# A change to a kernel

A Trainium2 kernel in Tile. Each change is traced through the code before it is run; then its result is given, and at the end why.

## The inputs

From the reference program:

~~~python
D_MODEL = 1024
BATCH = 1
SEQ = 512
DEPTH = 1
HEAD_DIM = 64
A_HEADS = 8
DIL_PATTERNS = ((128, 1), (512, 4), (2048, 16))
DIL_BLOCK = 128
B_HEADS = 8
B_KV_HEADS = 2
B_GROUP = B_HEADS // B_KV_HEADS
CMP_LEN = 32
CMP_STRIDE = 16
CMP_HIDDEN = 128
SEL_BLOCK = 64
SEL_TOPN = 16
SEL_Q_CHUNK = 64
CMP_OVERLAP = (1.0, 2.0, 2.0, 2.0, 1.0)
WIN_LEN = 512
WIN_BLOCK = 128
N_BRANCH = 3
REL_BUCKETS = 32
REL_MAX_DIST = 2048
N_HEADS_TOTAL = A_HEADS + B_HEADS
FFN_HIDDEN = ((-(-8 * D_MODEL // 3)) + 255) // 256 * 256
RMS_EPS = 1e-6
A_WIDTH = A_HEADS * HEAD_DIM
B_WIDTH = B_HEADS * HEAD_DIM
KV_WIDTH = B_KV_HEADS * HEAD_DIM
GATE_WIDTH = B_HEADS * N_BRANCH
IN_SPLITS = (A_WIDTH, A_WIDTH, A_WIDTH, B_WIDTH, KV_WIDTH, KV_WIDTH, KV_WIDTH, KV_WIDTH, KV_WIDTH, KV_WIDTH, GATE_WIDTH)
IN_WIDTH = sum(IN_SPLITS)
SCALE = HEAD_DIM ** -0.5
kernel_name = "hybrid_dilated_nsa_layer"
_drawn_inputs = setup_inputs
def setup_inputs(seed: int = 0) -> dict:
    key = jax.random.key(seed)
    ks = jax.random.split(key, 18)
    f32 = jnp.float32
    nrm = lambda k, shape, scale: jax.random.normal(k, shape, f32) * scale
    return {
        "x": nrm(ks[0], (BATCH, SEQ, D_MODEL), 1.0),
        "norm1_g": 1.0 + nrm(ks[1], (DEPTH, D_MODEL), 0.02),
        "w_in": nrm(ks[2], (DEPTH, D_MODEL, IN_WIDTH), D_MODEL ** -0.5),
        "rel_bias": nrm(ks[3], (REL_BUCKETS, N_HEADS_TOTAL), 0.1),
        "cmp_pos": nrm(ks[4], (DEPTH, CMP_LEN, HEAD_DIM), 0.2),
        "cmp_k_w1": nrm(ks[5], (DEPTH, CMP_LEN, HEAD_DIM, CMP_HIDDEN), (CMP_LEN * HEAD_DIM) ** -0.5),
        "cmp_k_b1": nrm(ks[6], (DEPTH, CMP_HIDDEN), 0.02),
        "cmp_k_w2": nrm(ks[7], (DEPTH, CMP_HIDDEN, HEAD_DIM), CMP_HIDDEN ** -0.5),
        "cmp_v_w1": nrm(ks[8], (DEPTH, CMP_LEN, HEAD_DIM, CMP_HIDDEN), (CMP_LEN * HEAD_DIM) ** -0.5),
        "cmp_v_b1": nrm(ks[9], (DEPTH, CMP_HIDDEN), 0.02),
        "cmp_v_w2": nrm(ks[10], (DEPTH, CMP_HIDDEN, HEAD_DIM), CMP_HIDDEN ** -0.5),
        "w_out": nrm(ks[11], (DEPTH, A_WIDTH + B_WIDTH, D_MODEL), (A_WIDTH + B_WIDTH) ** -0.5),
        "norm2_g": 1.0 + nrm(ks[12], (DEPTH, D_MODEL), 0.02),
        "w_gate": nrm(ks[13], (DEPTH, D_MODEL, FFN_HIDDEN), D_MODEL ** -0.5),
        "w_up": nrm(ks[14], (DEPTH, D_MODEL, FFN_HIDDEN), D_MODEL ** -0.5),
        "w_down": nrm(ks[15], (DEPTH, FFN_HIDDEN, D_MODEL), FFN_HIDDEN ** -0.5),
        "norm_f_g": 1.0 + nrm(ks[16], (D_MODEL,), 0.02),
    }
def setup_inputs(seed=0):
    import zlib
    import numpy as np
    out = dict(_drawn_inputs(seed))
    spreads = {}
    factors = {'norm1_g': 8.0,
     'rel_bias': 4.379,
     'cmp_k_b1': 8.0,
     'cmp_v_b1': 46.999,
     'norm2_g': 3.979,
     'norm_f_g': 8.154}
    for name, (base, spread) in spreads.items():
        noise = np.random.default_rng([zlib.crc32(name.encode()), seed]).standard_normal(out[name].shape)
        drawn = base * np.exp(spread * noise) if base else spread * noise
        out[name] = jnp.asarray(drawn.astype(out[name].dtype))
    for name, factor in factors.items():
        out[name] = (out[name] * factor).astype(out[name].dtype)
    return out
~~~

## The kernel

This version passes the check below.

~~~python
import math
from contextlib import ExitStack
import numpy as np
import concourse.bass as bass
import concourse.tile as tile
from concourse import mybir
from concourse.masks import make_identity
from concourse._compat import with_exitstack
F32 = mybir.dt.float32
F32R = mybir.dt.float32r
AF = mybir.ActivationFunctionType
ALU = mybir.AluOpType
P = 128
S = 512
D = 1024
NT = S // P
KT = D // P
DH = 64
NA = 8
NBH = 8
NPAIR = 4
NCMP = 32
CSTRIDE = 16
FFN = 2816
NJ = FFN // P
EPS = 1e-6
BIG = 1e30
TW = 640
WC = 512
RB = 32
LAST = 4
DELAY = 3
ORDER = [('a', 0), ('a', 1), ('b', 0), ('a', 2), ('b', 1), ('b', 2), ('a', 3), ('b', 3)]
BANKS = {"S": 2, "PT": 3, "O": 1, "proj": 2}
BUFS = {"w_raw": 3, "w_hl": 5, "pf": 2, "P": 2, "T": 2, "mf": 1, "oc": 1, "g": 2, "h1": 4, "pair": 1, "raw2": 4, "hl2": 2, "xe": 2, "xf": 1, "q": 6, "y": 2}
ENG = {"0": "apav", "ob": "ap", "s": "vvvp", "w": "avap", "m": "vp", "o0": "av", "b0": "vpvp", "v0": "vv", "r0":
    "avav", "c0": "vp", "o1": "vv", "q1": "vpap", "k1": "apvp", "b1": "vpap", "v1": "av", "r1": "apap", "c1": "ap",
    "o2": "vv", "q2": "apap", "k2": "vvap", "b2": "vvap", "o3": "ap", "q3": "avvv", "k3": "vpav", "b3": "vpav", "o4":
    "vp", "o5": "ap", "o6": "vp", "o7": "vp", "gu": "avav", "h": "vav",
    "d": "av", "t": "aavavaaa", "c": "v"}
MISC = {"qh": "a", "ql": "v", "kh": "a", "kl": "v", "mh": "a", "ml": "p", "rl": "v", "l0": "v", "l1": "v", "l2":
    "v", "l3": "v", "tr": "v", "tq": "v", "tk": "v", "tb": "v", "ts": "p", "tw": "v", "fh": "v", "oa": "v"}
PLAN = ("r0 b0 A00 r1 A01 c0 q1 k1 s c1 A10 w A11 v1 q2 v0 m B00s C0 B00w B01s k2 B01w b1 A20 A21 C1 b2 B10s "
        "B10w B11s o2 B11w b3 C2 B20s o1 B20w o6 B21s k3 q3 o4 B21w o3 A30 A31 C3 o7 o5 B30s o0 B30w B31s "
        "B31w")
@with_exitstack
def tile_hybrid_layer(ctx: ExitStack, tc: tile.TileContext, xT, w_qk0, w_t, w_av, w_vb, w_o, w_gu, w_d,
                      rel, pos2, cw1, cb1, cw2, gT, gf_row, oh, cmask, out):
    nc = tc.nc
    PS = bass.MemoryType.PSUM
    const = ctx.enter_context(tc.tile_pool(name="const", bufs=1))
    act = ctx.enter_context(tc.tile_pool(name="act", bufs=1))
    ws = ctx.enter_context(tc.tile_pool(name="ws", bufs=2))
    psum = ctx.enter_context(tc.tile_pool(name="psum", bufs=2, space=PS))
    dram = ctx.enter_context(tc.tile_pool(name="dram", bufs=1, space=bass.MemoryType.DRAM))
    def bank(tag):
        return psum.tile([P, 512], F32, name=tag, bufs=BANKS[tag])
    engines = {"a": nc.scalar, "v": nc.vector, "p": nc.gpsimd}
    def copy(e, out, in_):
        if e == "a":
            nc.scalar.copy(out, in_)
        else:
            engines[e].tensor_copy(out, in_)
    def tt(e, out, in0, in1, op):
        engines[e].tensor_tensor(out=out, in0=in0, in1=in1, op=op)
    def split(src, n, hi, lo):
        raw = ws.tile([P, WC], F32, name="w_raw", bufs=BUFS["w_raw"])
        nc.sync.dma_start(raw[:, :n], src)
        w = ws.tile([P, 2, WC], F32R, name="w_hl", bufs=BUFS["w_hl"])
        copy(hi, w[:, 0, :n], raw[:, :n])
        engines[lo].tensor_tensor(out=w[:, 1, :n], in0=raw[:, :n], in1=w[:, 0, :n].bitcast(F32), op=ALU.subtract)
        return w
    def mm3(ps, w, sl, xh, xl, first, last, skip=False):
        nc.tensor.matmul(ps, w[:, 0, sl], xh, start=first, stop=False, skip_group_check=skip)
        nc.tensor.matmul(ps, w[:, 0, sl], xl, start=False, stop=False, skip_group_check=skip)
        nc.tensor.matmul(ps, w[:, 1, sl], xh, start=False, stop=last, skip_group_check=skip)
    def mm3x(ps, xh, xl, w, sl, first, last):
        nc.tensor.matmul(ps, xh, w[:, 0, sl], start=first, stop=False)
        nc.tensor.matmul(ps, xh, w[:, 1, sl], start=False, stop=False)
        nc.tensor.matmul(ps, xl, w[:, 0, sl], start=False, stop=last)
    ident = const.tile([P, P], F32, name="ident")
    make_identity(nc, ident)
    ones = const.tile([P, P], F32, name="ones")
    nc.vector.memset(ones, 1.0)
    ii = const.tile([P, 64], F32, name="ii")
    nc.vector.tensor_tensor(out=ii, in0=ident[:, 0:64], in1=ident[:, 64:128], op=ALU.add)
    g_sb = const.tile([P, 2, KT], F32, name="g_sb")
    nc.sync.dma_start(g_sb, gT.rearrange("p (a k) -> p a k", a=2))
    cb_sb = const.tile([P, 2], F32, name="cb_sb")
    cw2_sb = const.tile([P, 3, DH], F32, name="cw2_sb")
    pos_sb = const.tile([P, 2, CSTRIDE], F32, name="pos_sb")
    cm_sb = const.tile([P, NT, NCMP], F32, name="cm_sb")
    rstd_t = const.tile([P, NT], F32, name="rstd_t")
    nrstd_t = const.tile([P, NT], F32, name="nrstd_t")
    gates = const.tile([P, NT, 24], F32, name="gates")
    nv = const.tile([P, NT], F32, name="nv")
    nt = const.tile([P, NT], F32, name="nt")
    def rsqrt_rows(parts, dst, pt):
        for t in range(NT):
            for n, a in enumerate(parts):
                nc.tensor.matmul(pt[:, t:t + 1], a[:, t * P:(t + 1) * P], ones[:, 0:1], start=n == 0,
                                 stop=n == len(parts) - 1)
        nc.vector.tensor_scalar(nv, pt[:, :NT], 1.0 / D, EPS, op0=ALU.mult, op1=ALU.add)
        nc.scalar.activation(nt, nv, AF.Sqrt)
        nc.vector.reciprocal(dst, nt)
        nc.vector.tensor_tensor(out=nt, in0=dst, in1=dst, op=ALU.mult)
        nc.vector.tensor_tensor(out=nt, in0=nt, in1=nv, op=ALU.mult)
        nc.vector.tensor_scalar(nt, nt, -0.5, 1.5, op0=ALU.mult, op1=ALU.add)
        nc.vector.tensor_tensor(out=dst, in0=dst, in1=nt, op=ALU.mult)
    def spread(rt, diag, ps):
        nc.vector.tensor_tensor(out=diag.rearrange("p (t c) -> p t c", t=NT),
                                in0=ident[:, None, :].to_broadcast([P, NT, P]),
                                in1=rt[:, :, None].to_broadcast([P, NT, P]), op=ALU.mult)
        nc.tensor.matmul(ps, ones, diag, start=True, stop=True)
        return ps
    ph1 = ExitStack()
    at = ph1.enter_context(tc.tile_pool(name="attn", bufs=2))
    rel_sb = const.tile([33, 16], F32, name="rel_sb")
    nc.sync.dma_start(rel_sb[0:32], rel)
    nc.vector.memset(rel_sb[32:33], 1.0)
    oh_sb = at.tile([33, 2, TW], F32, name="PTh")
    nc.sync.dma_start(oh_sb, oh.rearrange("b (a v) -> b a v", a=2))
    gd = dram.tile([16, RB, TW], F32, name="gd")
    gs = at.tile([16, 2, TW], F32, name="PTl")
    g1 = dram.tile([16, TW], F32, name="gh")
    warm = bank("S")
    for _ in range(12):
        nc.tensor.matmul(warm[:, :P], ones, ones, start=True, stop=True)
    for a in range(2):
        for c in range(2):
            pg = bank("proj")
            nc.tensor.matmul(pg[:16, :TW // 2], rel_sb, oh_sb[:, a, c * TW // 2:(c + 1) * TW // 2],
                             start=True, stop=True)
            nc.vector.tensor_copy(gs[:, a, c * TW // 2:(c + 1) * TW // 2], pg[:16, :TW // 2])
    nc.sync.dma_start(g1[0:8], gs[0:8, 0])
    nc.sync.dma_start(g1[8:16], gs[8:16, 1])
    xh = at.tile([P, KT, S], F32R, name="xh", bufs=1)
    xl = at.tile([P, KT, S], F32R, name="xl", bufs=1)
    acc = at.tile([P, S], F32, name="oc", bufs=BUFS["oc"])
    va = at.tile([P, NT, NA, P], F32R, name="va", bufs=1)
    vb = at.tile([P, NT, 4, P], F32R, name="vb", bufs=1)
    stat, ps_q, ps_k = bank("PT"), bank("PT"), bank("PT")
    ps_v = [bank("O"), bank("proj"), bank("proj"), bank("S")]
    wv = {}
    R1 = at.tile([P, S], F32, name="R1", bufs=1)
    def load(kt):
        xr = at.tile([P, S], F32, name="Qb", bufs=2)
        nc.sync.dma_start(xr, xT[kt * P:(kt + 1) * P, :])
        nc.scalar.activation(xh[:, kt], xr, AF.Copy, scale=g_sb[:, 0, kt:kt + 1])
        nc.vector.scalar_tensor_tensor(out=xl[:, kt], in0=xr, scalar=g_sb[:, 0, kt:kt + 1],
                                       in1=xh[:, kt].bitcast(F32), op0=ALU.mult, op1=ALU.subtract)
        wv[kt] = split(w_qk0[kt], 256, *ENG["0"][:2]), split(w_av[kt], 512, *ENG["0"][2:])
        if kt == 0:
            nc.scalar.activation(acc, xr, AF.Square)
        else:
            sq = at.tile([P, S], F32, name="PTh")
            nc.scalar.activation(sq, xr, AF.Square)
            nc.gpsimd.tensor_tensor(out=acc, in0=acc, in1=sq, op=ALU.add)
    def project_0(kt):
        for n, ps in enumerate((ps_q, ps_k)):
            mm3(ps, wv[kt][0], slice(n * P, (n + 1) * P), xh[:, kt], xl[:, kt], kt == 0, kt == KT - 1)
        for t in range(NT):
            tk = slice(t * P, (t + 1) * P)
            mm3x(ps_v[t], xh[:, kt, tk], xl[:, kt, tk], wv[kt][1], slice(0, 512), kt == 0, kt == KT - 1)
    for kt in range(KT):
        load(kt)
        if kt > 1:
            project_0(kt - 2)
    rsqrt_rows([acc], rstd_t, stat)
    nc.vector.tensor_scalar(nrstd_t, rstd_t, -1.0, None, op0=ALU.mult)
    diag = at.tile([P, S], F32, name="PTl")
    spread(rstd_t, diag, stat)
    nc.scalar.copy(R1, stat)
    project_0(KT - 2)
    project_0(KT - 1)
    def lay_bias(h):
        nc.sync.dma_start(gd[h:h + 1], g1[h:h + 1][:, None, :].to_broadcast([1, RB, TW]))
    def bias_table(h):
        t = at.tile([P, S], F32, name="T", bufs=BUFS["T"])
        for r in range(0, P, RB):
            ap = bass.AP(tensor=gd.tensor, offset=gd.offset + h * RB * TW + 127 - r, ap=[[TW - 1, RB], [1, S]])
            nc.sync.dma_start(t[r:r + RB], ap)
        return t
    def proj_t(i, tok):
        ps = bank("proj")
        for c in range(2):
            w = split(w_t[i, :, c * 512:(c + 1) * 512], 512, *ENG[tok][2 * c:2 * c + 2])
            for k in range(4):
                kt = 4 * c + k
                mm3(ps, w, slice(k * P, (k + 1) * P), xh[:, kt], xl[:, kt], kt == 0, kt == KT - 1)
        return ps
    def scaled(ps, scale, e="v"):
        f = at.tile([P, S], F32, name="pf", bufs=BUFS["pf"])
        if e == "v":
            nc.vector.scalar_tensor_tensor(out=f, in0=ps, scalar=scale, in1=R1, op0=ALU.mult, op1=ALU.mult)
        else:
            nc.scalar.activation(f, ps, AF.Copy, scale=scale)
            tt(e, f, f, R1, ALU.mult)
        return f
    def split_pair(f, hi, lo):
        n = at.tile([P, 2, S], F32R, name="pair", bufs=BUFS["pair"])
        copy(hi, n[:, 0], f)
        tt(lo, n[:, 1], f, n[:, 0].bitcast(F32), ALU.subtract)
        return n
    def place(dst, row, slot, n, s, part):
        nc.sync.dma_start(dst[row:row + 64, slot].bitcast(F32), n[64 * s:64 * s + 64, part].bitcast(F32))
    def make_q(ps, tag, bufs=1, e="v"):
        f = scaled(ps, -0.125, e)
        q = at.tile([P, 2, S], F32R, name=tag, bufs=bufs)
        n = split_pair(f, MISC["qh"], MISC["ql"])
        for s in range(2):
            place(q, 64 * s, s, n, s, 0)
            place(q, 64 - 64 * s, s, n, s, 1)
        return q
    KL = [at.tile([P, 2, S], F32R, name="KL%d" % n, bufs=1) for n in range(3)]
    for kl in KL:
        nc.gpsimd.memset(kl[64:128, 0].bitcast(F32), 0.0)
        nc.gpsimd.memset(kl[0:64, 1].bitcast(F32), 0.0)
    def make_k(ps, tag, which, bufs=1, e="v"):
        f = scaled(ps, 1.0, e)
        kd = at.tile([P, 2, S], F32R, name="KD" + tag, bufs=bufs)
        kl = KL[which]
        n = split_pair(f, MISC["kh"], MISC["kl"])
        for s in range(2):
            for row in (0, 64):
                place(kd, row, s, n, s, 0)
            place(kl, 64 * s, s, n, s, 1)
        return kd, kl
    def make_v(dst, ps, t):
        n = dst.shape[1]
        src = ps[:, :n * DH].rearrange("p (h d) -> p h d", d=DH)
        nc.scalar.activation(dst[:, :, 0:DH], src, AF.Copy, scale=rstd_t[:, t:t + 1])
        nc.vector.scalar_tensor_tensor(out=dst[:, :, DH:P], in0=src, scalar=rstd_t[:, t:t + 1],
                                       in1=dst[:, :, 0:DH].bitcast(F32), op0=ALU.mult, op1=ALU.subtract)
    def make_vb(t, ps):
        make_v(vb[:, t], ps, t)
        nc.scalar.activation(gates[:, t], ps[:, 256:280], AF.Exp, scale=nrstd_t[:, t:t + 1])
        nc.vector.tensor_scalar(gates[:, t], gates[:, t], 1.0, None, op0=ALU.add)
    def project_vb(ts, tok):
        tiles = [bank("proj") for _ in ts]
        for kt in range(KT):
            w = split(w_vb[kt], 280, *ENG[tok][:2])
            for t, ps in zip(ts, tiles):
                tk = slice(t * P, (t + 1) * P)
                mm3x(ps[:, :280], xh[:, kt, tk], xl[:, kt, tk], w, slice(0, 280), kt == 0, kt == KT - 1)
        for t, ps in zip(ts, tiles):
            make_vb(t, ps)
    mix2 = [[act.tile([P, KT // 2, S], F32R, name="act%d%d" % (x, c)) for c in range(2)] for x in range(2)]
    mixh, mixl = [[m[ft // 4][:, ft % 4] for ft in range(KT)] for m in mix2]
    PO = [0, 128, 384, 768]
    def attend(q, s, kd, kl, ks, T, v, o, gate, first, last):
        den = at.tile([P, NT], F32, name="den", bufs=4)
        mn = at.tile([P, NT], F32, name="mn", bufs=4)
        p = at.tile([P, 1280], F32, name="P", bufs=BUFS["P"])
        for group in ((3,), (2, 0), (1,)):
            sc = bank("S")
            for t in group:
                w = (t + 1) * P
                tk = slice(t * P, (t + 1) * P)
                sv = sc[:, S - w:] if t else sc[:, :w]
                nc.tensor.matmul(sv, q[:, s, tk], kd[:, ks, :w], start=True, stop=False)
                nc.tensor.matmul(sv, q[:, s, tk], kl[:, ks, :w], start=False, stop=True)
            for t in group:
                w = (t + 1) * P
                pp = p[:, PO[t]:PO[t] + w]
                sv = sc[:, S - w:] if t else sc[:, :w]
                nc.vector.tensor_tensor_reduce(out=pp, in0=sv, in1=T[:, S - w:], op0=ALU.add, op1=ALU.min,
                                               scale=1.0, scalar=3e38, accum_out=mn[:, t:t + 1])
                nc.scalar.activation(pp, pp, AF.Exp, bias=mn[:, t:t + 1], scale=-1.0, accum_out=den[:, t:t + 1])
        if gate is not None:
            nc.vector.scalar_tensor_tensor(out=den, in0=den, scalar=1e-30, in1=gates[:, :, gate], op0=ALU.max,
                                           op1=ALU.mult)
        nc.vector.reciprocal(den, den)
        ph = at.tile([P, 1664], F32R, name="PTh")
        pl = at.tile([P, 1664], F32R, name="PTl")
        for group in ((3,), (2, 0), (1,)):
            pt = bank("PT")
            for t in group:
                w = (t + 1) * P
                pp = p[:, PO[t]:PO[t] + w]
                nc.gpsimd.tensor_scalar(pp, pp, den[:, t:t + 1], 1.0, op0=ALU.mult, op1=ALU.mult)
                pv = pt[:, S - w:] if t else pt[:, :w]
                for kb in range(t + 1):
                    nc.tensor.transpose(pv[:, kb * P:(kb + 1) * P], pp[:, kb * P:(kb + 1) * P], ident)
            for t in group:
                w = (t + 1) * P
                pv = (pt[:, S - w:] if t else pt[:, :w]).rearrange("p (b c) -> p b c", c=P)
                ov = [bass.AP(tensor=x.tensor, offset=x.offset + P * t, ap=[x.ap[0], [384, t + 1], [1, P]])
                      for x in (ph, pl)]
                if MISC["l%d" % t] == "p":
                    pp = p[:, PO[t]:PO[t] + w].rearrange("p (b c) -> p b c", c=P)
                    nc.scalar.copy(pp, pv)
                    pv = pp
                nc.scalar.copy(ov[0], pv)
                tt(MISC["l%d" % t], ov[1], pv, ov[0].bitcast(F32), ALU.subtract)
        for x, kb in ((0, 0), (0, 3), (1, 0), (1, 3), (0, 1), (1, 1), (1, 2), (0, 2)):
            c0 = kb * 384 + kb * P
            n = S - kb * P
            if x == 0:
                nc.tensor.matmul(o[:, kb * P:], v(kb), ph[:, c0:c0 + n], start=first and kb == 0,
                                 stop=last and kb == 2)
            else:
                nc.tensor.matmul(o[:, kb * P:], v(kb), pl[:, c0:c0 + n], start=False, stop=False)
    def finish_head(o, s, c, mf):
        hs = slice(64 * s, 64 * s + 64)
        nc.scalar.copy(c[hs], o[64:128])
        if MISC["fh"] == "v":
            nc.vector.tensor_tensor(out=mf[hs], in0=o[0:64], in1=c[hs], op=ALU.add)
        else:
            nc.scalar.copy(mf[hs], o[0:64])
            tt(MISC["fh"], mf[hs], mf[hs], c[hs], ALU.add)
    def finish_pair(mf, ft):
        copy(MISC["mh"], mixh[ft], mf)
        engines[MISC["ml"]].tensor_tensor(out=mixl[ft], in0=mf, in1=mixh[ft].bitcast(F32), op=ALU.subtract)
    cu = at.tile([P, 2, 64], F32, name="cu", bufs=1)
    def blocks(i, wi, tok):
        f = scaled(proj_t(i, tok), 1.0, MISC["tr"])
        r = at.tile([P, 2, S], F32, name="Qb", bufs=2)
        nb = S - CSTRIDE
        for g in range(2):
            gp = slice(64 * g, 64 * g + 64)
            nc.gpsimd.memset(r[64:128, g, nb:], 0.0)
            for h, n in ((0, S), (1, nb)):
                hp = slice(64 * h, 64 * h + 64)
                nc.vector.tensor_tensor(out=r[hp, g, :n].rearrange("p (n l) -> p n l", l=CSTRIDE),
                                        in0=f[gp, S - n:].rearrange("p (n l) -> p n l", l=CSTRIDE), op=ALU.add,
                                        in1=pos_sb[gp, None, h].to_broadcast([64, n // CSTRIDE, CSTRIDE]))
        rhl = mix2[wi][1].rearrange("p (x g) s -> p x g s", x=2)
        nc.scalar.copy(rhl[:, 0], r)
        tt(MISC["rl"], rhl[:, 1], r, rhl[:, 0].bitcast(F32), ALU.subtract)
        return rhl
    def compress(rhl, wi, tok):
        ps = bank("proj")
        for c in range(4):
            w = split(cw1[wi, :, c * 512:(c + 1) * 512], 512, *ENG[tok][:2])
            for k in range(4):
                l = 4 * c + k
                nc.tensor.matmul(ps[:, :256].rearrange("p (a h) -> p a h", a=2),
                                 rhl.rearrange("p x g (n l) -> p (x g) n l", l=CSTRIDE)[:, :, :, l],
                                 w[:, :, k * P:(k + 1) * P], start=l == 0, stop=l == CSTRIDE - 1)
        t = at.tile([P, P], F32, name="ct", bufs=4)
        t2 = at.tile([P, P], F32, name="ct", bufs=4)
        nc.scalar.copy(t, ps[:, 128:256])
        nc.vector.tensor_tensor(out=t2, in0=ps[:, 0:128], in1=t, op=ALU.add)
        return t2
    u2 = at.tile([P, 2, 2, 2, NCMP], F32, name="u2", bufs=1)
    nc.gpsimd.memset(u2, 0.0)
    def compress_mlp(t2):
        u = cu
        t = at.tile([P, 2, 64], F32, name="ct", bufs=4)
        for wi in range(2):
            pu = bank("S")
            nc.tensor.matmul(pu[:, :64], t2[wi], ii, start=True, stop=True)
            nc.vector.tensor_scalar(u[:, wi], pu[:, :64], cb_sb[:, wi:wi + 1], None, op0=ALU.add)
        nc.vector.tensor_tensor(out=t, in0=u, in1=u, op=ALU.mult)
        nc.vector.tensor_scalar(t, t, 0.044715, 1.0, op0=ALU.mult, op1=ALU.add)
        nc.vector.tensor_tensor(out=t, in0=t, in1=u, op=ALU.mult)
        nc.scalar.activation(t, t, AF.Tanh, scale=math.sqrt(2.0 / math.pi))
        nc.vector.tensor_scalar(t, t, 1.0, 0.5, op0=ALU.add, op1=ALU.mult)
        nc.vector.tensor_tensor(out=u, in0=u, in1=t, op=ALU.mult)
        pk = bank("S")
        nc.tensor.matmul(pk[:, :64], cw2_sb[:, 0:2].rearrange("p a d -> p (a d)"), u[:, 0], start=True, stop=True)
        kc = at.tile([P, 2, 2, NCMP], F32R, name="kc", bufs=1)
        pkv = pk[:, :64].rearrange("p (g n) -> p g n", g=2)
        nc.scalar.copy(kc[:, :, 0], pkv)
        nc.vector.tensor_tensor(out=kc[:, :, 1], in0=pkv, in1=kc[:, :, 0].bitcast(F32), op=ALU.subtract)
        for g in range(2):
            nc.vector.tensor_copy(u2[:, g, :, g], u[:, 1, None, 32 * g:32 * g + 32].to_broadcast([P, 2, NCMP]))
        pv = bank("S")
        for g in range(2):
            nc.tensor.matmul(pv[:, g * DH:(g + 1) * DH], u2[:, g].rearrange("p x h n -> p (x h n)"), cw2_sb[:, 2],
                             start=True, stop=True)
        vc = at.tile([P, 2, P], F32R, name="vc", bufs=1)
        pvv = pv[:, :P].rearrange("p (g d) -> p g d", g=2)
        nc.scalar.copy(vc[:, :, 0:64], pvv)
        nc.vector.tensor_tensor(out=vc[:, :, 64:128], in0=pvv, in1=vc[:, :, 0:64].bitcast(F32), op=ALU.subtract)
        return kc, vc
    def cmp_probs(q, i, kc):
        sc = bank("S")
        sv = sc.rearrange("p (t s x n) -> p t s x n", t=NT, s=2, x=2)
        for t in range(NT):
            for s in range(2):
                nc.tensor.matmul(sv[:, t, s], q[:, s, t * P:(t + 1) * P], kc[:, s], start=True, stop=True)
        y = at.tile([P, NT, 2, NCMP], F32, name="cy")
        mn = at.tile([P, NT, 2], F32, name="cmn")
        den = at.tile([P, NT, 2], F32, name="cden")
        nc.vector.tensor_tensor(out=y, in0=sv[:, :, :, 0], in1=cm_sb[:, :, None, :].to_broadcast([P, NT, 2, NCMP]),
                                op=ALU.add)
        nc.vector.tensor_tensor(out=y, in0=sv[:, :, :, 1], in1=y, op=ALU.add)
        nc.vector.tensor_reduce(out=mn, in_=y, axis=mybir.AxisListType.X, op=ALU.min)
        nc.vector.tensor_scalar(mn, mn, 1e20, None, op0=ALU.min)
        yb = y.rearrange("p t s n -> p (t s) n")
        nc.gpsimd.tensor_tensor(out=yb, in0=yb, in1=mn.rearrange("p t s -> p (t s)")[:, :, None]
                                .to_broadcast([P, 2 * NT, NCMP]), op=ALU.subtract)
        nc.scalar.activation(y, y, AF.Exp, scale=-1.0)
        nc.vector.tensor_reduce(out=den, in_=y, axis=mybir.AxisListType.X, op=ALU.add)
        for s in range(2):
            nc.vector.scalar_tensor_tensor(out=den[:, :, s], in0=den[:, :, s], scalar=1e-30,
                                           in1=gates[:, :, 3 * (4 * s + i)], op0=ALU.max, op1=ALU.mult)
        nc.vector.reciprocal(den, den)
        nc.gpsimd.tensor_tensor(out=yb, in0=yb, in1=den.rearrange("p t s -> p (t s)")[:, :, None]
                                .to_broadcast([P, 2 * NT, NCMP]), op=ALU.mult)
        pt = bank("PT")
        for t in range(NT):
            nc.tensor.transpose(pt[:64, t * P:(t + 1) * P], y[:, t].rearrange("p s n -> p (s n)"), ident)
        c = at.tile([P, S], F32R, name="cp", bufs=1)
        nc.scalar.copy(c[0:64], pt[:64])
        nc.vector.tensor_tensor(out=c[64:128], in0=pt[:64], in1=c[0:64].bitcast(F32), op=ALU.subtract)
        return c
    hp = dram.tile([D, S], F32, name="hp")
    def out_a(f, tok):
        w = split(w_o[f, :, 0:512], 512, *ENG[tok][:2])
        ps = bank("proj")
        for ft in range(4):
            mm3(ps, w, slice(ft * P, (ft + 1) * P), mixh[ft], mixl[ft], ft == 0, ft == 3)
        xr = at.tile([P, S], F32, name="pf", bufs=BUFS["pf"])
        nc.sync.dma_start(xr, xT[f * P:(f + 1) * P, :])
        if MISC["oa"] == "v":
            nc.vector.tensor_tensor(out=xr, in0=ps, in1=xr, op=ALU.add)
        else:
            y = at.tile([P, S], F32, name="pf", bufs=BUFS["pf"])
            nc.scalar.copy(y, ps)
            tt(MISC["oa"], xr, xr, y, ALU.add)
        nc.sync.dma_start(hp[f * P:(f + 1) * P, :], xr)
    heads = [h for c, i in ORDER for h in ((2 * i, 2 * i + 1) if c == "a" else (NA + i, NA + 4 + i))]
    nc.sync.dma_start(cb_sb, cb1)
    nc.sync.dma_start(cw2_sb, cw2.rearrange("p (a d) -> p a d", a=3))
    nc.sync.dma_start(pos_sb, pos2.rearrange("p (h l) -> p h l", h=2))
    nc.sync.dma_start(cm_sb, cmask.rearrange("p (t n) -> p t n", t=NT))
    for h in heads:
        lay_bias(h)
    made = {}
    def pair_tiles(m):
        if ("mf", m) not in made:
            made["mf", m] = at.tile([P, S], F32, name="mf", bufs=BUFS["mf"]), at.tile([P, S], F32, name="oc", bufs=BUFS["oc"])
        return made["mf", m]
    def head_done(o, s, m):
        mf, c = pair_tiles(m)
        finish_head(o, s, c, mf)
        if s == 1:
            finish_pair(mf, m)
    def mix_a(i, s):
        o = bank("O")
        h = 2 * i + s
        attend(made["q", i], s, *made["k", i], s, bias_table(h), lambda kb: va[:, kb, h], o, None, True, True)
        head_done(o, s, ORDER.index(("a", i)))
    def mix_b(i, s, win):
        h = 4 * s + i
        q = made["b", i]
        if not win:
            made["T"], made["o"] = bias_table(NA + h), bank("O")
        T, o = made["T"], made["o"]
        if not win:
            attend(q, s, *made["ksl"], s, T, lambda kb: vb[:, kb, s], o, 3 * h + 1, True, False)
        else:
            attend(q, s, *made["kw"], s, T, lambda kb: vb[:, kb, 2 + s], o, 3 * h + 2, False, False)
            nc.tensor.matmul(o, made["mlp"][1][:, s], made["cmp", i], start=False, stop=True)
            head_done(o, s, ORDER.index(("b", i)))
    for t in range(NT):
        make_v(va[:, t], ps_v[t], t)
    made["q", 0], made["k", 0] = make_q(ps_q, "Qa"), make_k(ps_k, "a", 0)
    for step in PLAN.split():
        n, i = step[0], step[1:]
        if n == "A":
            mix_a(int(i[0]), int(i[1]))
        elif n == "B":
            mix_b(int(i[0]), int(i[1]), i[2] == "w")
        elif n == "C":
            made["cmp", int(i)] = cmp_probs(made["b", int(i)], int(i), made["mlp"][0])
        elif n == "q":
            made["q", int(i)] = make_q(proj_t(2 * int(i) - 2, step), "Qa", e=MISC["tq"])
        elif n == "k":
            made["k", int(i)] = make_k(proj_t(2 * int(i) - 1, step), "a", 0, e=MISC["tk"])
        elif n == "b":
            made["b", int(i)] = make_q(proj_t(10 + int(i), step), "Qb", 2, MISC["tb"])
        elif n == "s":
            made["ksl"] = make_k(proj_t(8, step), "b", 1, 2, MISC["ts"])
        elif n == "w":
            made["kw"] = make_k(proj_t(9, step), "b", 2, 2, MISC["tw"])
        elif n == "v":
            project_vb((2 * int(i), 2 * int(i) + 1), step)
        elif n == "r":
            made["r" + i] = blocks(6 + int(i), int(i), step)
        elif n == "c":
            made["c" + i] = compress(made["r" + i], int(i), step)
        elif n == "m":
            made["mlp"] = compress_mlp((made["c0"], made["c1"]))
        elif n == "o":
            out_a(int(i), step)
    ph1.close()
    ff = ctx.enter_context(tc.tile_pool(name="ff", bufs=2))
    HD = D // 2
    HS = S // 2
    HK = KT // 2
    def raw2():
        return ff.tile([P, 2, WC], F32, name="raw2", bufs=BUFS["raw2"])
    def split2(raw, hi, lo, w=None):
        if w is None:
            w = ff.tile([P, 2, 2, WC], F32R, name="hl2", bufs=BUFS["hl2"])
        copy(hi, w[:, 0], raw)
        tt(lo, w[:, 1], raw, w[:, 0].bitcast(F32), ALU.subtract)
        return w
    def raw1():
        return ws.tile([P, WC], F32, name="w_raw", bufs=BUFS["w_raw"])
    def split1(raw, hi, lo):
        w = ws.tile([P, 2, WC], F32R, name="w_hl", bufs=BUFS["w_hl"])
        copy(hi, w[:, 0], raw)
        tt(lo, w[:, 1], raw, w[:, 0].bitcast(F32), ALU.subtract)
        return w
    X1 = [ff.tile([P, HK, 2, HS], F32R, name="X1%d" % i, bufs=1) for i in range(2)]
    X2 = [ff.tile([P, HK, 5, HS], F32R, name="X2%d" % i, bufs=1) for i in range(2)]
    h1t = ff.tile([P, NT, D], F32, name="h1t", bufs=1)
    h1d = dram.tile([NT, P, D], F32, name="h1d")
    h1s = {}
    ng = ff.tile([P, KT], F32, name="ng", bufs=1)
    nc.vector.tensor_scalar(ng, g_sb[:, 1], -1.0, None, op0=ALU.mult)
    def turn(f):
        pt = bank("PT")
        for t in range(NT):
            nc.tensor.transpose(pt[:, t * P:(t + 1) * P], h1s[f][:, t * P:(t + 1) * P], ident)
        copy(ENG["t"][f], h1t[:, :, f * P:(f + 1) * P], pt.rearrange("p (t c) -> p t c", t=NT))
    def lower(k):
        e = ff.tile([P, 3, HS], F32, name="xe", bufs=BUFS["xe"])
        nc.scalar.activation(e[:, 0:3:2], h1s[k].rearrange("p (a n) -> p a n", a=2), AF.Copy, scale=ng[:, k:k + 1])
        tt("v", e[:, 1], e[:, 0], e[:, 2], ALU.subtract)
        copy("a", X1[0][:, k], e[:, 0:2])
        tt("v", X1[1][:, k], e[:, 0:2], X1[0][:, k].bitcast(F32), ALU.subtract)
        return e
    def upper(k, e):
        f = ff.tile([P, 5, HS], F32, name="xf", bufs=BUFS["xf"])
        nc.scalar.activation(f[:, 0:2], h1s[HK + k].rearrange("p (a n) -> p a n", a=2), AF.Copy,
                             scale=ng[:, HK + k:HK + k + 1])
        nc.vector.scalar_tensor_tensor(out=f[:, 2], in0=f[:, 1], scalar=-1.0, in1=e[:, 1], op0=ALU.mult,
                                       op1=ALU.subtract)
        tt("v", f[:, 3], f[:, 1], e[:, 2], ALU.subtract)
        nc.vector.scalar_tensor_tensor(out=f[:, 4], in0=f[:, 0], scalar=-1.0, in1=f[:, 2], op0=ALU.mult,
                                       op1=ALU.subtract)
        copy("p", X2[0][:, k], f)
        tt("v", X2[1][:, k], f, X2[0][:, k].bitcast(F32), ALU.subtract)
    last = []
    for k in range(HK):
        for n, f in enumerate((k, HK + k)):
            w = split(w_o[f, :, 512:1024], 512, *ENG["ob"])
            xr = ff.tile([P, S], F32, name="g", bufs=BUFS["g"])
            nc.sync.dma_start(xr, hp[f * P:(f + 1) * P, :])
            ps = bank(("proj", "S")[f % 2])
            for ft in range(4, KT):
                mm3(ps, w, slice((ft - 4) * P, (ft - 3) * P), mixh[ft], mixl[ft], ft == 4, ft == KT - 1)
            h1 = ff.tile([P, S], F32, name="h1", bufs=BUFS["h1"])
            h1s[f] = h1
            nc.vector.tensor_tensor(out=h1, in0=ps, in1=xr, op=ALU.add)
            if n == 0:
                e = lower(k)
            else:
                upper(k, e)
            last.append(f)
            if len(last) > DELAY:
                turn(last[len(last) - 1 - DELAY])
    for f in last[KT - DELAY:]:
        turn(f)
    ss = ff.tile([P, NT, 2], F32, name="ss", bufs=1)
    def square(t, c, x):
        junk = ff.tile([P, HD], F32, name="g", bufs=BUFS["g"])
        nc.scalar.activation(junk, x, AF.Square, scale=1.0 / 64, accum_out=ss[:, t, c:c + 1])
    def rsqrt(t, out):
        v, w, r = nv[:, t:t + 1], nt[:, t:t + 1], out[:, t:t + 1]
        nc.vector.tensor_scalar(v, ss[:, t, 1:2], ss[:, t, 0:1], EPS / 4, op0=ALU.add, op1=ALU.add)
        nc.scalar.activation(w, v, AF.Sqrt)
        nc.vector.reciprocal(r, w)
        nc.vector.tensor_scalar(w, r, v, w, op0=ALU.mult, op1=ALU.add)
        nc.vector.reciprocal(r, w)
    R2 = ff.tile([P, S], F32, name="R2", bufs=1)
    def second_norm():
        for t in range(NT):
            for c in range(2):
                square(t, c, h1t[:, t, c * HD:(c + 1) * HD])
        for t in range(NT):
            rsqrt(t, nrstd_t)
        stat = bank("O")
        diag = ff.tile([P, S], F32, name="g", bufs=BUFS["g"])
        spread(nrstd_t, diag, stat)
        nc.scalar.copy(R2, stat)
        for t in range(NT):
            nc.sync.dma_start(h1d[t], h1t[:, t])
    def weights(j):
        l0, l1, l2, c, d = raw2(), raw2(), raw2(), raw1(), raw1()
        nc.sync.dma_start(l0[:, 0], w_gu[j, 0, :, 0:WC])
        nc.sync.dma_start(c, w_gu[j, 1, :, 0:WC])
        nc.sync.dma_start(d, w_gu[j, 1, :, WC:])
        nc.sync.dma_start(l1[:, 1], w_gu[j, 0, :, WC:])
        tt("v", l0[:, 1], c, d, ALU.add)
        w0 = split2(l0, "a", "v")
        tt("v", l1[:, 0], l0[:, 1], l0[:, 0], ALU.add)
        w1 = split2(l1, "a", "v")
        tt("v", l2[:, 0], l1[:, 0], l1[:, 1], ALU.add)
        tt("v", l2[:, 1], c, l0[:, 0], ALU.add)
        return {"a": w0[:, :, 0], "S1": w0[:, :, 1], "S2": w1[:, :, 0], "b": w1[:, :, 1],
                "S4": split1(l2[:, 0], "a", "v"), "S3": split1(l2[:, 1], "a", "v"), "d": split1(d, "a", "v")}
    def product(ps, w, X, b, first):
        for k in range(HK):
            mm3(ps, w, slice(k * P, (k + 1) * P), X[0][:, k, b], X[1][:, k, b], first and k == 0, k == HK - 1, True)
    quads = ["act00", "act01", "act10", "act11"]
    zs = [q[:, i] for tag in quads for q in [act.tile([P, 4, S], F32, name=tag)] for i in range(4)]
    Z = ff.tile([P, KT, S], F32, name="h1t", bufs=1)
    zs += [Z[:, i] for i in range(NJ - 16)]
    def quarter():
        return ff.tile([P, HS], F32, name="q", bufs=BUFS["q"])
    def first_part(j):
        u = {"w": weights(j), "A": bank("S")[:, :HS], "B": bank("PT")[:, :HS], "C": bank("proj")[:, :HS],
             "y": ff.tile([P, S], F32, name="y", bufs=BUFS["y"]), "q1": quarter(), "p5": quarter(), "u2": quarter()}
        product(u["A"], u["w"]["a"], X1, 0, True)
        nc.scalar.copy(u["q1"], u["A"])
        product(u["C"], u["w"]["S1"], X1, 1, True)
        nc.scalar.copy(u["p5"], u["C"])
        return u
    def second_part(j, u):
        y, z = u["y"], zs[j]
        product(u["A"], u["w"]["S2"], X2, 2, False)
        nc.scalar.copy(u["u2"], u["A"])
        product(u["B"], u["w"]["b"], X2, 0, True)
        tt("v", y[:, :HS], u["B"], u["q1"], ALU.add)
        product(u["C"], u["w"]["S4"], X2, 1, False)
        tt("v", y[:, HS:], u["C"], u["u2"], ALU.add)
        tt("v", y, y, R2, ALU.mult)
        nc.scalar.activation(y, y, AF.Silu, scale=-1.0)
        product(u["A"], u["w"]["S3"], X2, 3, False)
        tt("v", z[:, HS:], u["A"], u["p5"], ALU.add)
    def third_part(j, u):
        y, z = u["y"], zs[j]
        product(u["A"], u["w"]["d"], X2, 4, False)
        tt("v", z[:, :HS], u["A"], y[:, :HS], ALU.mult)
        tt("v", z[:, HS:], z[:, HS:], y[:, HS:], ALU.mult)
    units = {0: first_part(0), 1: first_part(1)}
    second_norm()
    second_part(0, units[0])
    third_part(0, units[0])
    for j in range(1, NJ):
        if j > 1:
            units[j] = first_part(j)
            third_part(j - 1, units[j - 1])
        second_part(j, units[j])
    third_part(NJ - 1, units[NJ - 1])
    GT = [ff.tile([P, n, S], F32R, name=tag, bufs=1) for n, tag in ((4, "X10"), (4, "X11"), (10, "X20"), (10, "X21"))]
    GH = [GT[0][:, k] for k in range(4)] + [GT[2][:, k] for k in range(10)] + [GT[3][:, k] for k in range(8)]
    GL = [GT[1][:, k] for k in range(4)]
    def w_down(k, w=None):
        raw = raw2()
        nc.sync.dma_start(raw, w_d[k * P:(k + 1) * P, :].rearrange("p (a n) -> p a n", a=2))
        return split2(raw, *ENG["d"], w)
    def split_g(k):
        if k % 4 == 0 and k:
            q = act.tile([P, 4, S], F32R, name=quads[k // 4 - 1]) if k < 20 else GT[3][:, 8:]
            GL.extend(q[:, i] for i in range(min(4, NJ - k)))
        copy("a", GH[k], zs[k])
        tt("v", GL[k], zs[k], GH[k].bitcast(F32), ALU.subtract)
    def down(ps, t, c, k, w):
        tk = slice(t * P, (t + 1) * P)
        mm3x(ps[c][t], GH[k][:, tk], GL[k][:, tk], w[:, :, c], slice(0, HD), k == 0, k == NJ - 1)
    ps = [[bank(n) for n in ("S", "S", "proj", "proj")], [bank(n) for n in ("PT", "PT", "PT", "O")]]
    def h1_back(t):
        if t % 2 == 0:
            h1r.append(ff.tile([P, 2, D], F32, name=("X10", "X11")[t // 2], bufs=1))
        nc.sync.dma_start(h1r[t // 2][:, t % 2], h1d[t])
    def cell(t, c):
        return h1r[t // 2][:, t % 2, c * HD:(c + 1) * HD]
    h1r, gf, ws_last = [], [], []
    for k in range(NJ):
        if k < NJ - LAST:
            w = w_down(k)
        elif k < NJ - 2:
            ws_last.append(w_down(k))
        else:
            if k == NJ - 2:
                wx = ff.tile([P, 2, 2, 2, WC], F32R, name="X20", bufs=1)
            ws_last.append(w_down(k, wx[:, k - NJ + 2]))
        split_g(k)
        if k < NJ - LAST:
            for c in range(2):
                for t in range(NT):
                    down(ps, t, c, k, w)
        if k in (1, 2):
            gf.append(ff.tile([P, HD], F32, name="y", bufs=BUFS["y"]))
            nc.sync.dma_start(gf[-1], gf_row[:, (k - 1) * HD:k * HD].to_broadcast([P, HD]))
        if k in (7, 9, 11, 13):
            h1_back((k - 7) // 2)
    for t in range(NT):
        for c in range(2):
            for i, k in enumerate(range(NJ - LAST, NJ)):
                down(ps, t, c, k, ws_last[i])
            x = cell(t, c)
            nc.vector.scalar_tensor_tensor(out=x, in0=ps[c][t], scalar=nrstd_t[:, t:t + 1], in1=x, op0=ALU.mult,
                                           op1=ALU.add)
            square(t, c, x)
            if c == 0:
                tt(ENG["c"], x, x, gf[0], ALU.mult)
        rsqrt(t, rstd_t)
        r = rstd_t[:, t:t + 1]
        y = ff.tile([P, HD], F32, name="h1", bufs=BUFS["h1"])
        nc.vector.scalar_tensor_tensor(out=y, in0=cell(t, 1), scalar=r, in1=gf[1], op0=ALU.mult, op1=ALU.mult)
        nc.sync.dma_start(out[t * P:(t + 1) * P, HD:], y)
        x = cell(t, 0)
        nc.scalar.activation(x, x, AF.Copy, scale=r)
        nc.scalar.dma_start(out[t * P:(t + 1) * P, :HD], x)
def _bucket(dist):
    d = np.maximum(dist, 1).astype(np.float32)
    large = 16 + (np.log(d / np.float32(16)) / np.float32(math.log(128.0)) * np.float32(16)).astype(np.int32)
    return np.where(dist < 16, dist, np.minimum(large, 31))
def _constants():
    delta = 511 - np.arange(TW)
    ok = (delta >= 0) & (delta < S)
    b = _bucket(np.clip(delta, 0, S))
    mult = (delta <= 128).astype(np.int32) + (delta % 4 == 0) + (delta % 16 == 0)
    oh = np.zeros((33, 2, TW), np.float32)
    for a in range(2):
        live = ok & (mult > 0) if a == 0 else ok
        oh[b[live], a, np.nonzero(live)[0]] = -1.0
        oh[32, a] = np.where(live, -np.log(np.maximum(mult, 1)).astype(np.float32) if a == 0 else np.float32(0), BIG)
    q = np.arange(P)[:, None, None] + P * np.arange(NT)[None, :, None]
    n = np.arange(NCMP)[None, None, :]
    cm = np.where(CSTRIDE * n + 31 <= q, 0.0, BIG).astype(np.float32)
    return oh.reshape(33, 2 * TW), cm.reshape(P, NT * NCMP)
def _cols(w, idx):
    k = w.shape[0]
    return np.ascontiguousarray(w[:, idx].reshape(k // P, P, len(idx)).transpose(1, 0, 2)).reshape(P, -1)
def kernel(**inputs):
    import concourse.bacc as _bacc
    from concourse.bass_utils import run_bass_kernel_spmd as _run
    i = {k: np.asarray(v) for k, v in inputs.items()}
    wi = i["w_in"][0]
    r = np.arange
    pairs_b = [np.concatenate([r(64) + 64 * p, r(64) + 64 * (p + 4)]) for p in range(4)]
    t_cols = []
    for p in range(1, 4):
        t_cols += [128 * p + r(128), 512 + 128 * p + r(128)]
    t_cols += [2048 + r(128), 2176 + r(128), 2304 + r(128), 2560 + r(128)]
    t_cols += [1536 + pb for pb in pairs_b]
    w_t = np.stack([_cols(wi, c) for c in t_cols])
    w_qk0 = wi[:, np.concatenate([r(128), 512 + r(128)])].reshape(KT, P, 256)
    w_av = wi[:, 1024:1536].reshape(KT, P, 512)
    w_vb = wi[:, np.concatenate([2432 + r(128), 2688 + r(128), 2816 + r(24)])].reshape(KT, P, 280)
    ra, rb = [128 * p + r(128) for p in range(4)], [512 + pb for pb in pairs_b]
    rows = np.concatenate([(ra if c == "a" else rb)[p] for c, p in ORDER])
    wo = i["w_out"][0][rows]
    w_o = np.stack([_cols(wo, 128 * f + r(128)) for f in range(KT)])
    w_gu = np.stack([np.stack([_cols(i[n][0], 128 * j + r(128)) for n in ("w_gate", "w_up")]) for j in range(NJ)])
    def w1(w):
        return w[0].reshape(2, 16, 64, P).transpose(0, 2, 1, 3).reshape(P, 2048)
    oh, cm = _constants()
    arrays = {
        "xT": i["x"][0].T, "w_qk0": w_qk0, "w_t": w_t, "w_av": w_av, "w_vb": w_vb, "w_o": w_o, "w_gu": w_gu, "w_d": i["w_down"][0],
        "rel": i["rel_bias"],
        "pos2": np.tile(i["cmp_pos"][0].reshape(2, 16, 64).transpose(2, 0, 1).reshape(64, 32), (2, 1)),
        "cw1": np.stack([w1(i["cmp_k_w1"]), w1(i["cmp_v_w1"])]),
        "cb1": np.stack([i["cmp_k_b1"][0], i["cmp_v_b1"][0]], axis=1),
        "cw2": np.concatenate([i["cmp_k_w2"][0], i["cmp_k_w2"][0], i["cmp_v_w2"][0]], axis=1),
        "gT": np.concatenate([i[n].reshape(KT, P).T for n in ("norm1_g", "norm2_g")], axis=1),
        "gf": i["norm_f_g"].reshape(1, D),
        "oh": oh, "cmask": cm,
    }
    arrays = {f"in_{k}_dram": np.ascontiguousarray(v) for k, v in arrays.items()}
    nc = _bacc.Bacc("TRN2", target_bir_lowering=False, num_devices=1, dynamic_dma_scratch_size=4096)
    args = [nc.dram_tensor(k, v.shape, mybir.dt.from_np(v.dtype), kind="ExternalInput").ap()
            for k, v in arrays.items()]
    args.append(nc.dram_tensor("out_0_dram", (S, D), F32, kind="ExternalOutput").ap())
    with tile.TileContext(nc, schedule_with_timeline_sim=True) as tc:
        tile_hybrid_layer(tc, *args)
    res = _run(nc, [arrays], core_ids=[0])
    return np.ascontiguousarray(res.results[0]["out_0_dram"])[None]
~~~

## The check

Each version is built for the chip and then run in the instruction-level simulator with its race detector on. The run must end, and the outputs must be finite and agree with the reference within bounds. A version can fail by a data race, a semaphore race, a deadlock, NaN or inf, wrong values, a read of memory that it has not written, or a refusal by the build. The simulator fills memory that was never written with NaN and refuses most reads of bytes that still belong to an earlier tile. Tile gives a tile its slot at its first write; tiles of one tag take their slots in the order in which the code first writes them, while other ready work may be reordered; a deadlock over slots is found when the kernel is built.

## Change 1, to the kernel above

~~~diff
--- before.py
+++ after.py
@@ -32,12 +32,12 @@
 DELAY = 3
 ORDER = [('a', 0), ('a', 1), ('b', 0), ('a', 2), ('b', 1), ('b', 2), ('a', 3), ('b', 3)]
 BANKS = {"S": 2, "PT": 3, "O": 1, "proj": 2}
-BUFS = {"w_raw": 3, "w_hl": 5, "pf": 2, "P": 2, "T": 2, "mf": 1, "oc": 1, "g": 2, "h1": 4, "pair": 1, "raw2": 4, "hl2": 2, "xe": 2, "xf": 1, "q": 6, "y": 2}
+BUFS = {"w_raw": 3, "w_hl": 5, "pf": 2, "P": 2, "T": 2, "mf": 1, "oc": 1, "g": 3, "h1": 4, "pair": 1, "raw2": 6, "hl2": 3, "xe": 4, "xf": 2}
 ENG = {"0": "apav", "ob": "ap", "s": "vvvp", "w": "avap", "m": "vp", "o0": "av", "b0": "vpvp", "v0": "vv", "r0":
     "avav", "c0": "vp", "o1": "vv", "q1": "vpap", "k1": "apvp", "b1": "vpap", "v1": "av", "r1": "apap", "c1": "ap",
     "o2": "vv", "q2": "apap", "k2": "vvap", "b2": "vvap", "o3": "ap", "q3": "avvv", "k3": "vpav", "b3": "vpav", "o4":
     "vp", "o5": "ap", "o6": "vp", "o7": "vp", "gu": "avav", "h": "vav",
-    "d": "av", "t": "aavavaaa", "c": "v"}
+    "d": "av", "t": "aaaaaaaa", "c": "v"}
 MISC = {"qh": "a", "ql": "v", "kh": "a", "kl": "v", "mh": "a", "ml": "p", "rl": "v", "l0": "v", "l1": "v", "l2":
     "v", "l3": "v", "tr": "v", "tq": "v", "tk": "v", "tb": "v", "ts": "p", "tw": "v", "fh": "v", "oa": "v"}
 PLAN = ("r0 b0 A00 r1 A01 c0 q1 k1 s c1 A10 w A11 v1 q2 v0 m B00s C0 B00w B01s k2 B01w b1 A20 A21 C1 b2 B10s "
@@ -535,29 +535,18 @@
         tt("v", f[:, 3], f[:, 1], e[:, 2], ALU.subtract)
         nc.vector.scalar_tensor_tensor(out=f[:, 4], in0=f[:, 0], scalar=-1.0, in1=f[:, 2], op0=ALU.mult,
                                        op1=ALU.subtract)
-        copy("p", X2[0][:, k], f)
+        copy("a", X2[0][:, k], f)
         tt("v", X2[1][:, k], f, X2[0][:, k].bitcast(F32), ALU.subtract)
-    last = []
-    for k in range(HK):
-        for n, f in enumerate((k, HK + k)):
-            w = split(w_o[f, :, 512:1024], 512, *ENG["ob"])
-            xr = ff.tile([P, S], F32, name="g", bufs=BUFS["g"])
-            nc.sync.dma_start(xr, hp[f * P:(f + 1) * P, :])
-            ps = bank(("proj", "S")[f % 2])
-            for ft in range(4, KT):
-                mm3(ps, w, slice((ft - 4) * P, (ft - 3) * P), mixh[ft], mixl[ft], ft == 4, ft == KT - 1)
-            h1 = ff.tile([P, S], F32, name="h1", bufs=BUFS["h1"])
-            h1s[f] = h1
-            nc.vector.tensor_tensor(out=h1, in0=ps, in1=xr, op=ALU.add)
-            if n == 0:
-                e = lower(k)
-            else:
-                upper(k, e)
-            last.append(f)
-            if len(last) > DELAY:
-                turn(last[len(last) - 1 - DELAY])
-    for f in last[KT - DELAY:]:
-        turn(f)
+    def out_b(f):
+        xr = ff.tile([P, S], F32, name="g", bufs=BUFS["g"])
+        nc.sync.dma_start(xr, hp[f * P:(f + 1) * P, :])
+        w = split(w_o[f, :, 512:1024], 512, *ENG["ob"])
+        ps = bank(("proj", "S")[f % 2])
+        for ft in range(4, KT):
+            mm3(ps, w, slice((ft - 4) * P, (ft - 3) * P), mixh[ft], mixl[ft], ft == 4, ft == KT - 1)
+        h1 = ff.tile([P, S], F32, name="h1", bufs=BUFS["h1"])
+        h1s[f] = h1
+        nc.vector.tensor_tensor(out=h1, in0=ps, in1=xr, op=ALU.add)
     ss = ff.tile([P, NT, 2], F32, name="ss", bufs=1)
     def square(t, c, x):
         junk = ff.tile([P, HD], F32, name="g", bufs=BUFS["g"])
@@ -571,9 +560,6 @@
         nc.vector.reciprocal(r, w)
     R2 = ff.tile([P, S], F32, name="R2", bufs=1)
     def second_norm():
-        for t in range(NT):
-            for c in range(2):
-                square(t, c, h1t[:, t, c * HD:(c + 1) * HD])
         for t in range(NT):
             rsqrt(t, nrstd_t)
         stat = bank("O")
@@ -599,15 +585,10 @@
     def product(ps, w, X, b, first):
         for k in range(HK):
             mm3(ps, w, slice(k * P, (k + 1) * P), X[0][:, k, b], X[1][:, k, b], first and k == 0, k == HK - 1, True)
-    quads = ["act00", "act01", "act10", "act11"]
-    zs = [q[:, i] for tag in quads for q in [act.tile([P, 4, S], F32, name=tag)] for i in range(4)]
-    Z = ff.tile([P, KT, S], F32, name="h1t", bufs=1)
-    zs += [Z[:, i] for i in range(NJ - 16)]
-    def quarter():
-        return ff.tile([P, HS], F32, name="q", bufs=BUFS["q"])
-    def first_part(j):
-        u = {"w": weights(j), "A": bank("S")[:, :HS], "B": bank("PT")[:, :HS], "C": bank("proj")[:, :HS],
-             "y": ff.tile([P, S], F32, name="y", bufs=BUFS["y"]), "q1": quarter(), "p5": quarter(), "u2": quarter()}
+    def first_part(j, w=None):
+        q = ff.tile([P, 3, HS], F32, name="xe", bufs=BUFS["xe"])
+        u = {"w": w or weights(j), "A": bank("S")[:, :HS], "B": bank("PT")[:, :HS], "C": bank("proj")[:, :HS],
+             "y": ff.tile([P, S], F32, name="g", bufs=BUFS["g"]), "q1": q[:, 0], "p5": q[:, 1], "u2": q[:, 2]}
         product(u["A"], u["w"]["a"], X1, 0, True)
         nc.scalar.copy(u["q1"], u["A"])
         product(u["C"], u["w"]["S1"], X1, 1, True)
@@ -630,8 +611,30 @@
         product(u["A"], u["w"]["d"], X2, 4, False)
         tt("v", z[:, :HS], u["A"], y[:, :HS], ALU.mult)
         tt("v", z[:, HS:], z[:, HS:], y[:, HS:], ALU.mult)
-    units = {0: first_part(0), 1: first_part(1)}
+    es, ahead = [], {}
+    for f in range(KT):
+        out_b(f)
+        if f < HK:
+            es.append(lower(f))
+        else:
+            upper(f - HK, es[f - HK])
+        if f >= DELAY:
+            turn(f - DELAY)
+        if f == 2 or f == 5:
+            ahead[f // 3] = weights(f // 3)
+        if f == DELAY + 3:
+            for t in range(NT):
+                square(t, 0, h1t[:, t, :HD])
+    for f in range(KT - DELAY, KT):
+        turn(f)
+    for t in range(NT):
+        square(t, 1, h1t[:, t, HD:])
+    units = {j: first_part(j, ahead[j]) for j in range(2)}
     second_norm()
+    quads = ["act00", "act01", "act10", "act11"]
+    zs = [q[:, i] for tag in quads for q in [act.tile([P, 4, S], F32, name=tag)] for i in range(4)]
+    Z = ff.tile([P, KT, S], F32, name="h1t", bufs=1)
+    zs += [Z[:, i] for i in range(NJ - 16)]
     second_part(0, units[0])
     third_part(0, units[0])
     for j in range(1, NJ):
@@ -679,7 +682,7 @@
                 for t in range(NT):
                     down(ps, t, c, k, w)
         if k in (1, 2):
-            gf.append(ff.tile([P, HD], F32, name="y", bufs=BUFS["y"]))
+            gf.append(ff.tile([P, HD], F32, name="g", bufs=BUFS["g"]))
             nc.sync.dma_start(gf[-1], gf_row[:, (k - 1) * HD:k * HD].to_broadcast([P, HD]))
         if k in (7, 9, 11, 13):
             h1_back((k - 7) // 2)
~~~

### Trace

1. The diff, in order.
 - `BUFS`: "g" 2→3, "raw2" 4→6, "hl2" 2→3, "xe" 2→4, "xf" 1→2; "q" and "y" removed; "w_raw" 3 and "w_hl" 5 unchanged.
 - `ENG["t"]`: every PSUM copy in `turn` moves to ScalarE.
 - `upper`: the copy into `X2[0]` moves from GpSimd to ScalarE.
 - The w_o loop becomes `out_b(f)`; f now runs 0..7 instead of 0,4,1,5,...
 - `second_norm` loses its squares.
 - `first_part`: takes a ready `w`; q1/p5/u2 become slices of one "xe" tile; y uses tag "g".
 - New driver loop: `out_b`, `lower`/`upper`, `turn`, `weights(0)` at f = 2, `weights(1)` at f = 5, squares at f = 6.
 - `quads`, `zs`, `Z` move below `second_norm`.
 - `gf` moves to tag "g".

2. SBUF space in bytes per partition.
 - ff: raw2 24576, hl2 24576, xe 12288, xf 10240, g 6144, h1 8192, X1 16384, X2 40960, h1t 16384, R2 2048, ng and ss 64. The sum is 161856.
 - ws: w_raw 3·2048 + w_hl 5·4096 = 26624. act: 4·8192 = 32768. const: 3360 with 32-byte padding.
 - Total: 224608. With `dynamic_dma_scratch_size=4096` taken from 229376 there remain 225280, which leaves 672 bytes.
 - Is that reserve the one the builder uses? The attn phase of the passing kernel adds up to 159104 + 32768 + 26624 + 3360 = 221856, above the 212992 that a 16 KiB reserve would leave, so the smaller reserve must be in force. The margin is thin but positive, apart from any builder constants that are not printed.

3. Moved copies. `nc.scalar.copy` from PSUM to `h1t` and from the SBUF tile `f` to the float32r `X2[0]` are both legal ScalarE operands. The Trainium skill's PSUM page lists ScalarE as a PSUM reader. Operands are in order.

4. "h1", 4 slots. Tile f = 4 needs tile 0, whose last read is `turn(0)` at f = 3. Tile 7 needs tile 3, turned at f = 6. `h1s[HK+k]` is read by `upper` in its own trip. The order f = 0..7 fits four slots.

5. "xe", 4 slots. `es[0..3]` fill all four; `upper(k, es[k])` releases them at f = 4..7. The q tiles of units 0 and 1 come later in the code and need two of these. In the main loop at most two or three q tiles are live. This alone does not block.

6. "g", 3 slots. xr and junk tiles are short-lived; diag is first written before y0. At the end gf[0] and gf[1] stay live while junk tiles pass through the third slot. Does junk wait on a gf slot? Slots come from a free pool, so junk takes the remaining free one. No cycle is seen here.

7. Squares. `square(t, 0, ...)` at f = 6 comes after `turn(3)`, so columns 0..511 of h1t are written. The second half follows the turns of 5, 6 and 7. `rsqrt` in `second_norm` then reads both columns of ss. Every column has a writer first.

8. `zs` and Z. No z is written before `second_part(0)`, so the moved `act.tile` calls change nothing about the slots, and the names are bound before the first call. Z's first write, at j = 16, follows the h1d stores of h1t.

9. "w_hl", 5 slots, tile by tile. `weights(j)` makes three through `split1`: "S4", "S3", "d". `out_b` makes one through `split`.
 - f = 0, 1, 2: three `out_b` tiles, each released after its matmuls.
 - `weights(0)`: S4_0, S3_0, d_0. Three slots held.
 - f = 3, 4, 5: `out_b` tiles pass through the remaining two slots.
 - `weights(1)`: S4_1 and S3_1 take those two. Five of five are held. d_1 needs a sixth.
 - f = 6 and f = 7: one more tile each, after d_1 in the tag's first-write order.

10. Who can free a slot for d_1? S4_0 is read by `product(u["C"], u["w"]["S4"], X2, 1, False)` and S3_0 by `product(u["A"], u["w"]["S3"], X2, 3, False)`, both in `second_part(0)`; d_0 is read by `product(u["A"], u["w"]["d"], X2, 4, False)` in `third_part(0)`. Each product runs `for k in range(HK)` and so reads `X2[0][:, 3]`. S4_1 and S3_1 have the same readers one unit later.

11. Who writes that column? `upper(3, es[3])` at f = 7, from `h1s[7]`, which is the result of `out_b(7)`. Its matmuls read `w = split(w_o[f, :, 512:1024], ...)`, a "w_hl" tile. Column k = 2 likewise needs `out_b(6)`.

12. Does reordering escape? Tiles of one tag are first written in code order, so the `out_b(6)` tile cannot be written before d_1. Even if it could once S4_1 and S3_1 are in place, all five slots are occupied by tiles whose readers need X2 complete. The chain closes: d_1 waits for a slot of unit 0; unit 0 waits for `X2[:, 2]` and `X2[:, 3]`; those wait for `out_b(6)` and `out_b(7)`; those wait behind d_1.

13. Why did the same six tiles pass before? There `first_part(0)` and `first_part(1)` followed the whole w_o loop, so X2 was already being completed without any "w_hl" tile queued behind d_1. d_1 could then wait for `second_part(0)`, which needed only unit 0's own weights. The early call is what adds the dependency.

14. "hl2" for a second look: w0 and w1 of two units make four tiles for three slots, so w1_1 waits for w0_0, whose S1 and a are read in `first_part(0)`. That needs `bank("S")` for A0, ordered after `out_b(7)`'s bank, since 7 % 2 = 1 gives "S". `out_b(7)` in turn needs the "w_hl" tile queued after S4_1, and S4_1's source `l2[:, 0]` does not need w1_1. Program order inside `weights(1)` may add to the block, but the "w_hl" cycle stands without it.

15. Weighing. The space sum is close but fits by the printed figures, and the gf slots close through the free pool. The "w_hl" cycle depends on no timing: five slots, six weight tiles held ahead of two needed `out_b` tiles. The forecast is a deadlock over slots, found when the kernel is scheduled at build.

Verdict before the run: it deadlocks (chance of passing: 4 in 100).

### Result

The version deadlocked.

~~~text
DeadlockException: Deadlock detected!
Tile hl2_3564 (needed by I-3565, InstTensorCopy from kernel.py::61) is waiting for a slot of tag 'hl2' (without tag= or offset=, a tile's tag is its name) of pool 'ff' (bufs=3); all of that tag's slots are held by hl2_3429, hl2_3433, hl2_3560.
Tile w_raw_3904 (needed by I-3907, InstDMACopy from kernel.py::574) is waiting for a slot of tag 'w_raw' (without tag= or offset=, a tile's tag is its name) of pool 'ws' (bufs=3); all of that tag's slots are held by w_raw_3554, w_raw_3580, w_raw_3623.
Tile w_hl_3575 (needed by I-3576, InstTensorCopy from kernel.py::61) is waiting for a slot of tag 'w_hl' (without tag= or offset=, a tile's tag is its name) of pool 'ws' (bufs=5); all of that tag's slots are held by w_hl_3438, w_hl_3441, w_hl_3444, w_hl_3569, w_hl_3572.
If the tiles on a line above must be live at the same time, raise bufs= for their tag or give some of them another tag.
  line 768, in kernel: with tile.TileContext(nc, schedule_with_timeline_sim=True) as tc:
~~~

## Trying a fix

Steps 9 to 12 found it: w_hl_3575 is "d" of unit 1, with unit 0's three tiles and S4 and S3 of unit 1 in the five slots. `weights(1)` must follow the last `out_b` tile of "w_hl"; `weights(0)` can stay early.

~~~diff
--- before.py
+++ after.py
@@ -621,6 +621,6 @@
         if f >= DELAY:
             turn(f - DELAY)
-        if f == 2 or f == 5:
-            ahead[f // 3] = weights(f // 3)
+        if f == 2 or f == 7:
+            ahead[f // 7] = weights(f // 7)
         if f == DELAY + 3:
             for t in range(NT):
~~~

The `out_b` tiles of f = 3 to 7 pass through two free slots, so X2 completes without unit 1. Then d of unit 1 waits only for `second_part(0)`, and its second "hl2" tile for `first_part(0)`. The keys 2 // 7 = 0 and 7 // 7 = 1 are right. No space is added. The 672-byte margin and the shared "g" and "xe" slots remain the main risks, both counted as closing. Chance of passing: 88 in 100.

The patched version passed the check.

The run confirms for the check that placing `weights(1)` after `out_b(7)` cures the fault; the patched version was not run on a chip. It gives up the earlier place of unit 1's `weights` call in the code, after `out_b(5)`. "`weights(1)` must follow the last `out_b` tile" is too strong: unit 1's w0 and w1 use "hl2", and only S4, S3 and d of unit 1 take "w_hl" slots. Splitting `weights` there is another place to mend, untested.

## Why change 1 failed

The deciding rule is Tile's: tiles of one tag are first written in code order, so a tile without a slot holds back every later tile of its tag, even one that its holders' readers need. Before the change, the whole w_o loop came before both `weights` calls. Its "w_hl" tiles were therefore never queued behind a tile of `weights`, and a waiting d could not keep X2 incomplete.

On a chip. The build stops while the instructions are being ordered, so no program exists and nothing reaches a chip.

The trace in hindsight. Steps 9 to 12 decided it, and the message's five "w_hl" holders fit their count. Step 1's "every PSUM copy in `turn` moves to ScalarE" is false: against "aavavaaa" only f = 2 and f = 4 change. Step 15's "six weight tiles held" is false: five are held and the sixth waits. Step 14 stated the "hl2" wait, and the message confirms it. Step 2 rested on unprinted builder constants, but its sum (224608 of 225280 bytes) stands on a recount. The patched version passed with `BUFS` as change 1 set it, so for the check the space fits and the "g" slots of step 6 close.

To carry over. When a change prefetches tiles ahead of a loop's last trips, count per tag the slots held by tiles whose readers need those trips. If the trips' own tiles of that tag come later in code order and no slot is left, the build deadlocks.
